# A change to a kernel

A Trainium2 kernel in Tile. Each change is traced through the code before it is run; then its result is given, and at the end why.

## The reference

~~~python
import math
import jax, jax.numpy as jnp
from jax import lax
import numpy as np
D_MODEL = 1024
BATCH = 1
SEQ = 256
DEPTH = 2
N_MIXERS = 2
N_POOL_LAYERS = (DEPTH + 1) // 2
N_MOBA_LAYERS = DEPTH // 2
POOL_WINDOWS = (2, 4, 8, 16)
N_POOL_GROUPS = len(POOL_WINDOWS)
POOL_GROUP = D_MODEL // N_POOL_GROUPS
HEAD_DIM = 64
N_HEADS = D_MODEL // HEAD_DIM
MOBA_BLOCK = 256
MOBA_TOPK = 3
Q_CHUNK = 128
NUM_BUCKETS = 32
MAX_DISTANCE = 1024
D_FF = 4 * D_MODEL
EPS = 1e-6
kernel_name = "hybrid_pool_moba_adaln_block"
def rmsnorm(x, g):
    xf = x.astype(jnp.float32)
    y = xf * lax.rsqrt(jnp.mean(xf * xf, axis=-1, keepdims=True) + EPS)
    return (y * g.astype(jnp.float32)).astype(x.dtype)
def modulate(h, shift, scale):
    return h * (1 + scale[:, None, :]) + shift[:, None, :]
def t5_bucket(dist):
    max_exact = NUM_BUCKETS // 2
    nf = jnp.maximum(dist, 1).astype(jnp.float32)
    large = max_exact + (jnp.log(nf / max_exact) / math.log(MAX_DISTANCE / max_exact)
                         * (NUM_BUCKETS - max_exact)).astype(jnp.int32)
    large = jnp.minimum(large, NUM_BUCKETS - 1)
    return jnp.where(dist < max_exact, dist, large)
def pool_mixer(h, w_pool, pool_scale):
    B, S, D = h.shape
    hf = h.astype(jnp.float32)
    cs = jnp.concatenate([jnp.zeros((B, 1, D), jnp.float32), jnp.cumsum(hf, axis=1)], axis=1)
    t = jnp.arange(S)
    groups = []
    for g, w in enumerate(POOL_WINDOWS):
        sl = slice(g * POOL_GROUP, (g + 1) * POOL_GROUP)
        cs_g = cs[:, :, sl]
        lo = jnp.maximum(t + 1 - w, 0)
        win_sum = cs_g[:, 1:] - jnp.take(cs_g, lo, axis=1)
        cnt = jnp.minimum(t + 1, w).astype(jnp.float32)[None, :, None]
        groups.append(win_sum / cnt - hf[:, :, sl])
    pooled = jnp.stack(groups, axis=2)
    y = jnp.einsum('bsgi,gio->bsgo', pooled, w_pool.astype(jnp.float32)).reshape(B, S, D)
    return (y * pool_scale.astype(jnp.float32)).astype(h.dtype)
def moba_attention(h, w_qkv, w_o, rel_bias):
    B, S, D = h.shape
    H, Dh, BL = N_HEADS, HEAD_DIM, MOBA_BLOCK
    qkv = h @ w_qkv
    q, k, v = jnp.split(qkv, 3, axis=-1)
    q = q.reshape(B, S, H, Dh).transpose(0, 2, 1, 3)
    k = k.reshape(B, S, H, Dh).transpose(0, 2, 1, 3)
    v = v.reshape(B, S, H, Dh).transpose(0, 2, 1, 3)
    nb = -(-S // BL)
    pad = nb * BL - S
    kb = jnp.pad(k, ((0, 0), (0, 0), (0, pad), (0, 0))).reshape(B, H, nb, BL, Dh)
    vb = jnp.pad(v, ((0, 0), (0, 0), (0, pad), (0, 0))).reshape(B, H, nb, BL, Dh)
    kmean = jnp.mean(kb.astype(jnp.float32), axis=3)
    top = min(MOBA_TOPK, nb - 1)
    scale = HEAD_DIM ** -0.5
    rb = rel_bias.astype(jnp.float32)
    rbT = rb.T
    bi = jnp.arange(B)[:, None, None]
    hi = jnp.arange(H)[None, :, None]
    hi4 = jnp.arange(H)[None, :, None, None]
    n_chunks = S // Q_CHUNK
    def chunk_fn(ci):
        s0 = ci * Q_CHUNK
        qf = lax.dynamic_slice_in_dim(q, s0, Q_CHUNK, axis=2).astype(jnp.float32)
        tq = s0 + jnp.arange(Q_CHUNK)
        own = s0 // BL
        k_own = lax.dynamic_index_in_dim(kb, own, axis=2, keepdims=False)
        v_own = lax.dynamic_index_in_dim(vb, own, axis=2, keepdims=False)
        dist_own = tq[:, None] - (own * BL + jnp.arange(BL))[None, :]
        bias_own = rb[t5_bucket(jnp.maximum(dist_own, 0))].transpose(2, 0, 1)[None]
        logit_own = jnp.einsum('bhqd,bhkd->bhqk', qf, k_own.astype(jnp.float32)) * scale + bias_own
        logit_own = jnp.where((dist_own >= 0)[None, None], logit_own, -jnp.inf)
        logits = []
        sel = []
        if top > 0:
            gate = jnp.einsum('bhqd,bhnd->bhqn', qf, kmean)
            past = jnp.arange(nb) < own
            gate = jnp.where(past[None, None, None], gate, -jnp.inf)
            _, idx = lax.top_k(gate, top)
            for r in range(top):
                idx_r = idx[..., r]
                k_sel = kb[bi, hi, idx_r]
                kpos = idx_r[..., None] * BL + jnp.arange(BL)
                dist = tq[None, None, :, None] - kpos
                bias_r = rbT[hi4, t5_bucket(jnp.maximum(dist, 0))]
                lg = jnp.einsum('bhqd,bhqkd->bhqk', qf, k_sel.astype(jnp.float32)) * scale + bias_r
                lg = jnp.where((idx_r < own)[..., None], lg, -jnp.inf)
                logits.append(lg)
                sel.append(idx_r)
        logits.append(logit_own)
        p = jax.nn.softmax(jnp.concatenate(logits, axis=-1), axis=-1)
        out = jnp.einsum('bhqk,bhkd->bhqd', p[..., top * BL:], v_own.astype(jnp.float32))
        for r in range(top):
            v_sel = vb[bi, hi, sel[r]]
            out = out + jnp.einsum('bhqk,bhqkd->bhqd', p[..., r * BL:(r + 1) * BL],
                                   v_sel.astype(jnp.float32))
        return out.astype(h.dtype)
    o = lax.map(chunk_fn, jnp.arange(n_chunks))
    o = o.transpose(1, 0, 3, 2, 4).reshape(B, S, D)
    return o @ w_o
def squared_relu_mlp(h, w_up, w_down):
    a = jax.nn.relu(h @ w_up)
    return (a * a) @ w_down
def setup_inputs(seed: int = 0) -> dict:
    key = jax.random.key(seed)
    ks = jax.random.split(key, 16)
    f32 = jnp.float32
    D = D_MODEL
    nrm = lambda k, shape, s: jax.random.normal(k, shape, f32) * s
    return {
        "x": nrm(ks[0], (BATCH, SEQ, D), 1.0),
        "c": nrm(ks[1], (BATCH, D), 1.0),
        "rel_bias": nrm(ks[2], (NUM_BUCKETS, N_HEADS), 0.5),
        "w_mod": nrm(ks[3], (DEPTH, D, 6 * D), 0.5 * D ** -0.5),
        "b_mod": nrm(ks[4], (DEPTH, 6 * D), 0.02),
        "norm_mix": 1.0 + nrm(ks[5], (DEPTH, D), 0.02),
        "norm_mlp": 1.0 + nrm(ks[6], (DEPTH, D), 0.02),
        "w_pool": nrm(ks[7], (N_POOL_LAYERS, N_POOL_GROUPS, POOL_GROUP, POOL_GROUP), POOL_GROUP ** -0.5),
        "pool_scale": 1.0 + nrm(ks[8], (N_POOL_LAYERS, D), 0.05),
        "w_qkv": nrm(ks[9], (N_MOBA_LAYERS, D, 3 * D), D ** -0.5),
        "w_o": nrm(ks[10], (N_MOBA_LAYERS, D, D), D ** -0.5),
        "w_up": nrm(ks[11], (DEPTH, D, D_FF), D ** -0.5),
        "w_down": nrm(ks[12], (DEPTH, D_FF, D), D_FF ** -0.5),
        "norm_final": 1.0 + nrm(ks[13], (D,), 0.02),
    }
def reference(x, c, rel_bias, w_mod, b_mod, norm_mix, norm_mlp, w_pool, pool_scale,
              w_qkv, w_o, w_up, w_down, norm_final):
    c_act = jax.nn.silu(c)
    for i in range(DEPTH):
        mod = c_act @ w_mod[i] + b_mod[i]
        sh1, sc1, g1, sh2, sc2, g2 = jnp.split(mod, 6, axis=-1)
        h = modulate(rmsnorm(x, norm_mix[i]), sh1, sc1)
        if i % N_MIXERS == 0:
            y = pool_mixer(h, w_pool[i // N_MIXERS], pool_scale[i // N_MIXERS])
        else:
            y = moba_attention(h, w_qkv[i // N_MIXERS], w_o[i // N_MIXERS], rel_bias)
        x = x + g1[:, None, :] * y
        h = modulate(rmsnorm(x, norm_mlp[i]), sh2, sc2)
        x = x + g2[:, None, :] * squared_relu_mlp(h, w_up[i], w_down[i])
    return rmsnorm(x, norm_final)
_drawn_inputs = setup_inputs
def setup_inputs(seed=0):
    import zlib
    import numpy as np
    out = dict(_drawn_inputs(seed))
    spreads = {}
    factors = {'norm_mix': 8.0,
     'norm_mlp': 4.482,
     'pool_scale': 4.186,
     'norm_final': 7.333,
     'rel_bias': 5.39}
    for name, (base, spread) in spreads.items():
        noise = np.random.default_rng([zlib.crc32(name.encode()), seed]).standard_normal(out[name].shape)
        drawn = base * np.exp(spread * noise) if base else spread * noise
        out[name] = __import__('jax').numpy.asarray(drawn.astype(out[name].dtype))
    for name, factor in factors.items():
        out[name] = (out[name] * factor).astype(out[name].dtype)
    return out
~~~

## The kernel

This version passes the check below.

~~~python
from collections import deque
from contextlib import ExitStack
import concourse.bass as bass
import concourse.tile as tile
from concourse import mybir
from concourse._compat import with_exitstack
F32 = mybir.dt.float32
F32R = mybir.dt.float32r
AF = mybir.ActivationFunctionType
ALU = mybir.AluOpType
AX = mybir.AxisListType
PSUM = bass.MemoryType.PSUM
P = 128
S = 256
D = 1024
KD = D // P
FF = 4 * D
KF = FF // P
H = 16
DH = 64
NP = H // 2
WINDOWS = (2, 4, 8, 16)
PAD = 8
EPS = 1e-6
NBUCKET = 32
REV = P - 1 + S
MASKED = -1e30
TPC = 16
HALF = TPC // 2
LO = S + 2
V_BMOD = 0
V_NMIX = V_BMOD + 2 * 6 * KD
V_NMLP = V_NMIX + 2 * KD
V_PSC = V_NMLP + 2 * KD
V_NF = V_PSC + KD
V_C = V_NF + KD
V_RC = V_C + KD
V_ID = V_RC + 4 * 16
V_ALL = V_ID + P
ON_PE = {(0, 1, 1), (0, 1, 3), (0, 0, 0), (0, 0, 2), (0, 2, 0), (0, 2, 2), (0, 4, 0)}
G = 6
def k_major_first(ns, kt, g):
    return [(n, k) for k in range(kt) for n in ns[:g]] + [(n, k) for n in ns[g:] for k in range(kt)]
UP_ORDER = k_major_first(list(range(KF)), KD, G)
DN_ORDER = k_major_first(list(range(KD)), KF, 0)
QKV_SEQ = [(0, 0), (0, 1), (1, 0), (1, 1), (0, 2), (1, 2)]
for _p in range(2, NP):
    QKV_SEQ += [(_p, 0), (_p, 1)] + ([(_p - 1, 2)] if _p > 2 else [])
QKV_SEQ += [(NP - 1, 2)]
QKV_ORDER = k_major_first([3 * p + j for p, j in QKV_SEQ], KD, G)
WO_G = 5
WO_ORDER = (
    [(n, k) for n in range(WO_G) for k in range(KD - 1)]
    + [(n, KD - 1) for n in range(WO_G)]
    + [(n, k) for n in range(WO_G, KD) for k in range(KD)]
)
UP_STEPS = KF * KD // HALF
DN_STEPS = UP_STEPS
QKV_STEPS = 3 * NP * KD // HALF
WO_STEPS = KD * KD // HALF
STEP_DN0 = UP_STEPS
STEP_QKV = STEP_DN0 + DN_STEPS
STEP_WO = STEP_QKV + QKV_STEPS
STEP_UP1 = STEP_WO + WO_STEPS
STEP_DN1 = STEP_UP1 + UP_STEPS
N_STEPS = STEP_DN1 + DN_STEPS
def spread(first, last, n):
    return [first + (last - first) * i // n for i in range(n)]
LATE_MODS = [(i, m, j) for i, m in ((0, 5), (1, 1), (1, 0), (1, 2), (1, 4), (1, 3), (1, 5)) for j in range(4)]
LATE_STEPS = (
    spread(6, STEP_DN0, 14)
    + spread(STEP_DN0, STEP_QKV - 2, 24)
    + spread(STEP_QKV + 7, STEP_WO - 3, 10)
    + spread(STEP_UP1 + 8, STEP_DN1 - 2, 8)
)
AHEAD = 2
RAW_BUFS = 5
def load_order():
    order = []
    for j in range(4):
        order += [("m", 0, 1, j), ("m", 0, 0, j)]
    order.append(("p",))
    order += [("m", 0, 2, j) for j in range(4)]
    for j in range(4):
        order += [("m", 0, 4, j), ("m", 0, 3, j)]
        if j < 3:
            order.append(("w", j))
    late = 0
    for h in range(4, N_STEPS):
        while late < len(LATE_STEPS) and LATE_STEPS[late] <= h:
            if late % 2 == 0:
                order.append(("m",) + LATE_MODS[late // 2])
            late += 1
        if (h + AHEAD) % 2 == 0 and h + AHEAD < N_STEPS:
            order.append(("w", (h + AHEAD) // 2))
    return order
LOADS = load_order()
@with_exitstack
def tile_hybrid_pool_moba(
    ctx: ExitStack,
    tc: tile.TileContext,
    xT: bass.AP,
    c: bass.AP,
    small: bass.AP,
    rel_bias: bass.AP,
    w_mod: bass.AP,
    w_pool: bass.AP,
    w_all: bass.AP,
    onehot: bass.AP,
    out: bass.AP,
):
    nc = tc.nc
    const = ctx.enter_context(tc.tile_pool(name="const", bufs=1))
    raw_p = ctx.enter_context(tc.tile_pool(name="raw", bufs=RAW_BUFS))
    split_p = ctx.enter_context(tc.tile_pool(name="split", bufs=AHEAD + 1))
    xp = ctx.enter_context(tc.tile_pool(name="xp", bufs=1))
    act = ctx.enter_context(tc.tile_pool(name="act", bufs=1))
    tmp = ctx.enter_context(tc.tile_pool(name="tmp", bufs=2))
    dram = ctx.enter_context(tc.tile_pool(name="dram", bufs=1, space=bass.MemoryType.DRAM))
    ps = ctx.enter_context(tc.tile_pool(name="ps", bufs=8, space=PSUM))
    ctx.enter_context(tc.manual_schedule())
    def bank(name):
        return ps.tile([P, 512], F32, tag="ps", name=name)
    def al_tile(shape, name, dt=F32):
        return act.tile(shape, dt, tag="al", bufs=KF, name=name)
    def hl_tile(name):
        return act.tile([P, 2 * S + 4], F32R, tag="hl", bufs=KD, name=name)
    loaded = {}
    n_issued = [0]
    def issue():
        i = n_issued[0]
        if i == len(LOADS):
            return
        n_issued[0] += 1
        key = LOADS[i]
        src = {"m": lambda: w_mod[key[1], key[2] * 4 + key[3]], "p": lambda: w_pool[0], "w": lambda: w_all[key[1]]}
        t = raw_p.tile([P, TPC * P], F32, tag="raw", name="raw_" + "_".join(str(a) for a in key))
        nc.sync.dma_start(t, src[key[0]]())
        loaded[key] = t
    cb = const.tile([P, D], F32, name="cb")
    nc.scalar.dma_start(cb, bass.AP(tensor=c.tensor, offset=c.offset, ap=[[0, P], [1, D]]))
    vec = const.tile([P, V_ALL], F32, name="vec")
    nc.scalar.dma_start(vec, small)
    x = xp.tile([P, KD, S], F32, name="x")
    xs = [x[:, k] for k in range(KD)]
    for i in range(2):
        h = KD // 2
        nc.scalar.dma_start(
            x[:, i * h : (i + 1) * h], xT[:, i * h * S : (i + 1) * h * S].rearrange("p (a b) -> p a b", a=h)
        )
    for _ in range(RAW_BUFS):
        issue()
    ident = vec[:, V_ID : V_ID + P]
    rc = vec[:, V_RC : V_RC + 64].rearrange("p (a b) -> p a b", a=4)
    ones = const.tile([P, 1], F32, name="ones")
    nc.vector.memset(ones, 1.0)
    epsc = const.tile([P, 1], F32, name="epsc")
    nc.vector.memset(epsc, EPS)
    warm = const.tile([P, 1], F32, name="warm")
    nc.scalar.activation(warm, ones, AF.Silu)
    cact = const.tile([P, D], F32, name="cact")
    nc.scalar.activation(cact, cb, AF.Silu)
    ccol = const.tile([P, KD], F32, name="ccol")
    nc.scalar.activation(ccol, vec[:, V_C : V_C + KD], AF.Silu)
    junk = cb
    rb = const.tile([NBUCKET, H], F32, name="rb")
    nc.gpsimd.dma_start(rb, rel_bias)
    oh = const.tile([NBUCKET, S], F32, name="oh")
    nc.gpsimd.dma_start(oh, onehot)
    brow = const.tile([H, REV], F32, name="brow")
    nc.gpsimd.memset(brow[:, : P - 1], MASKED)
    ready = deque()
    def split_half(raw, half, name):
        sl = slice(half * HALF * P, (half + 1) * HALF * P)
        hi = split_p.tile([P, HALF * P], F32R, tag="whi", name=f"{name}_hi")
        lo = split_p.tile([P, HALF * P], F32R, tag="wlo", name=f"{name}_lo")
        nc.scalar.copy(hi, raw[:, sl])
        nc.vector.tensor_sub(lo, raw[:, sl], hi.bitcast(F32))
        if half == 1:
            issue()
        return [(hi[:, t * P : (t + 1) * P], lo[:, t * P : (t + 1) * P]) for t in range(HALF)]
    def split(h):
        if h < N_STEPS:
            ready.extend(split_half(loaded["w", h // 2], h % 2, f"w{h}"))
    def mm_wide(b, w, hl, start, stop):
        hi, lo = w
        nc.tensor.matmul(b, hi, hl[:, : 2 * S], start=start, stop=False)
        nc.tensor.matmul(b[:, S:], lo, hl[:, :S], start=False, stop=stop)
    def mm_sum(dst, w, xh, xl, start, stop):
        hi, lo = w
        nc.tensor.matmul(dst, hi, xh, start=start, stop=False)
        nc.tensor.matmul(dst[:, :S], hi, xl, start=False, stop=False)
        nc.tensor.matmul(dst, lo, xh, start=False, stop=stop)
    mods = {(i, m): const.tile([P, KD], F32, name=f"mod{i}_{m}") for i in range(2) for m in range(6)}
    known = set()
    def mod_bias(layer, m, j):
        b0 = V_BMOD + (layer * 6 + m) * KD + 2 * j
        return vec[:, b0 : b0 + 2]
    def mod_dve(key, a):
        layer, m, j = key
        raw = loaded[("m",) + key].rearrange("p (a b) -> p a b", a=2)
        dst = mods[layer, m][:, 2 * j : 2 * j + 2]
        nc.vector.scalar_tensor_tensor(
            junk, raw[:, a], 1.0, cact, op0=ALU.mult, op1=ALU.mult, accum_out=dst[:, a : a + 1]
        )
        if a == 1:
            nc.vector.tensor_add(dst, dst, mod_bias(*key))
            known.add(key)
            issue()
    pm = {}
    def mod_pe(key):
        w = loaded[("m",) + key].rearrange("p (k n) -> p k n", k=KD)
        pm[key] = bank(f"pm{key[0]}_{key[1]}_{key[2]}")
        for a in range(2):
            for k in range(KD):
                nc.tensor.matmul(
                    pm[key][:, a : a + 1], w[:, k, a * P : (a + 1) * P], ccol[:, k : k + 1],
                    start=k == 0, stop=k == KD - 1,
                )
        issue()
    def mod(*key):
        if key in ON_PE:
            if key not in pm:
                mod_pe(key)
            layer, m, j = key
            nc.vector.tensor_add(mods[layer, m][:, 2 * j : 2 * j + 2], pm[key][:, :2], mod_bias(*key))
            known.add(key)
        else:
            mod_dve(key, 0)
            mod_dve(key, 1)
    def gain(layer, m, v0, g, j0=0, j1=KD):
        assert all((layer, m, j) in known for j in range(j0 // 2, j1 // 2))
        v = v0 + layer * KD
        nc.vector.scalar_tensor_tensor(
            g[:, j0:j1], mods[layer, m][:, j0:j1], 1.0, vec[:, v + j0 : v + j1], op0=ALU.add, op1=ALU.mult
        )
    def modv(layer, m):
        assert all((layer, m, j) in known for j in range(4)), (layer, m)
        return mods[layer, m]
    class Rms:
        def __init__(self, name):
            self.name = name
            self.bank = None
            self.sq = {}
            self.acc = None
        def square(self, k):
            t = tmp.tile([P, S], F32, tag="sq", bufs=3, name=f"{self.name}_sq{k}")
            nc.scalar.activation(t, xs[k], AF.Square)
            self.sq[k] = t
        def fold(self, k):
            if k == 0:
                self.acc = xp.tile([P, S], F32, tag="ssq", bufs=1, name=f"{self.name}_acc")
                nc.scalar.activation(self.acc, xs[k], AF.Square)
            else:
                self.square(k)
                nc.vector.tensor_add(self.acc, self.acc, self.sq.pop(k))
        def sums(self, sq, stop):
            first = self.bank is None
            if first:
                self.bank = bank(f"{self.name}_rms")
            for t in range(2):
                nc.tensor.matmul(
                    self.bank[:, t : t + 1], sq[:, t * P : (t + 1) * P], ones, start=first and t == 0, stop=stop,
                    skip_group_check=True,
                )
        def rstd(self):
            n = self.name
            s = tmp.tile([P, 2], F32, tag="s", name=f"{n}_s")
            nc.scalar.activation(s, self.bank[:, :2], AF.Sqrt, scale=1.0 / D, bias=epsc)
            v = tmp.tile([P, 2], F32, tag="v", name=f"{n}_v")
            nc.vector.tensor_scalar(v, self.bank[:, :2], -0.5 / D, -0.5 * EPS, op0=ALU.mult, op1=ALU.add)
            y = tmp.tile([P, 2], F32, tag="y", name=f"{n}_y")
            nc.vector.reciprocal(y, s)
            q = tmp.tile([P, 2], F32, tag="q", name=f"{n}_q")
            nc.vector.tensor_mul(q, y, y)
            nc.vector.tensor_mul(q, q, v)
            self.r = tmp.tile([P, 2], F32, tag="r", name=f"{n}_r")
            nc.vector.scalar_tensor_tensor(self.r, q, 1.5, y, op0=ALU.add, op1=ALU.mult)
        def spread(self):
            for t in range(2):
                nc.tensor.matmul(
                    self.bank[:, S + t * P : S + (t + 1) * P], self.r[:, t : t + 1].to_broadcast([P, P]), ident,
                    start=True, stop=True,
                )
            return self.bank[:, S : 2 * S]
        def to_sbuf(self):
            R = tmp.tile([P, S], F32, tag="R", name=f"{self.name}_R")
            nc.scalar.copy(R, self.bank[:, S : 2 * S])
            return R
    def scaled(k, R, name):
        t = al_tile([P, S], f"{name}_xr{k}")
        nc.vector.tensor_mul(t, xs[k], R)
        return t
    def modulated(name, k, xr, gs, sh, t):
        h = tmp.tile([P, S], F32, tag="h", name=f"{name}_h{k}")
        nc.scalar.activation(h, xr, AF.Identity, bias=sh[:, k : k + 1], scale=gs[:, k : k + 1])
        nc.scalar.copy(t[:, :S], h)
        nc.vector.tensor_sub(t[:, S : 2 * S], h, t[:, :S].bitcast(F32))
    def unnormed(name, k, gs):
        t = hl_tile(f"{name}_raw{k}")
        nc.scalar.activation(t[:, :S], xs[k], AF.Copy, scale=gs[:, k : k + 1])
        nc.vector.scalar_tensor_tensor(
            t[:, LO : LO + S], xs[k], gs[:, k : k + 1], t[:, :S].bitcast(F32), op0=ALU.mult, op1=ALU.subtract
        )
        return t
    def shift_columns(t, k, sh):
        nc.scalar.copy(t[:, S : S + 1], sh[:, k : k + 1])
        nc.vector.tensor_sub(t[:, S + 1 : LO], sh[:, k : k + 1], t[:, S : S + 1].bitcast(F32))
    def unnormed_out(b, R, name):
        u = tmp.tile([P, S], F32, tag="u", name=f"{name}_u")
        nc.vector.tensor_mul(u, b[:, :S], R)
        e = tmp.tile([P, 1], F32, tag="b", bufs=4, name=f"{name}_b")
        nc.vector.tensor_reduce(e, b[:, S:LO], axis=AX.X, op=ALU.add)
        return u, e
    def joined(dst, b):
        t = tmp.tile([P, S], F32, tag="rt", name="jt")
        nc.scalar.copy(t, b[:, S:])
        nc.vector.tensor_add(dst, b[:, :S], t)
    def residual(b, k, gate):
        t = tmp.tile([P, S], F32, tag="rt", name="rt")
        nc.scalar.activation(t, b[:, S:], AF.Copy, scale=gate[:, k : k + 1])
        nc.vector.tensor_add(t, t, xs[k])
        nc.vector.scalar_tensor_tensor(xs[k], b[:, :S], gate[:, k : k + 1], t, op0=ALU.mult, op1=ALU.add)
    def residual_sum(src, k, gate):
        nc.vector.scalar_tensor_tensor(xs[k], src, gate[:, k : k + 1], xs[k], op0=ALU.mult, op1=ALU.add)
    rms = Rms("n0")
    for k in range(KD):
        rms.square(k)
        rms.sums(rms.sq.pop(k), k == KD - 1)
    mod(0, 1, 0)
    rms.rstd()
    rms.spread()
    R = rms.to_sbuf()
    xr = [scaled(k, R, "n0") for k in range(KD)]
    gs = const.tile([P, KD], F32, name="gs0_1")
    pl = []
    pads = {}
    def pad_tile(name, clear):
        t = al_tile([P, 2, PAD + S], name)
        if clear:
            nc.gpsimd.memset(t[:, :, :PAD], 0.0)
        return t
    def mixer_in(g):
        w = WINDOWS[g]
        gain(0, 1, V_NMIX, gs, 2 * g, 2 * g + 2)
        sh = mods[0, 0]
        h = pad_tile(f"ph{g}", True)
        for a in range(2):
            k = 2 * g + a
            nc.scalar.activation(h[:, a, PAD:], xr[k], AF.Identity, bias=sh[:, k : k + 1], scale=gs[:, k : k + 1])
        cur, step = h, 1
        while step < w:
            nxt = pad_tile(f"win{g}_{step}", 2 * step < w)
            nc.vector.tensor_add(nxt[:, :, PAD:], cur[:, :, PAD:], cur[:, :, PAD - step : PAD + S - step])
            cur, step = nxt, 2 * step
        pd = al_tile([P, 2, S], f"pd{g}")
        nc.vector.scalar_tensor_tensor(
            pd, cur[:, :, PAD:], 1.0 / w, h[:, :, PAD:], op0=ALU.mult, op1=ALU.subtract
        )
        e = tmp.tile([P, 2, 16], F32, tag="pe", name=f"pe{g}")
        nc.vector.tensor_mul(
            e[:, :, : w - 1], cur[:, :, PAD : PAD + w - 1], rc[:, g : g + 1, : w - 1].to_broadcast([P, 2, w - 1])
        )
        nc.vector.tensor_sub(pd[:, :, : w - 1], e[:, :, : w - 1], h[:, :, PAD : PAD + w - 1])
        ph = al_tile([P, 2, S], f"plh{g}", F32R)
        nc.scalar.copy(ph, pd)
        pll = al_tile([P, 2, S], f"pll{g}", F32R)
        nc.vector.tensor_sub(pll, pd, ph.bitcast(F32))
        pl.append((ph, pll))
    mod_pe((0, 0, 0))
    mod_pe((0, 1, 1))
    mod(0, 0, 1)
    mod(0, 0, 0)
    mixer_in(0)
    mod_pe((0, 0, 2))
    mod(0, 1, 2)
    mod(0, 1, 1)
    mixer_in(1)
    mod_pe((0, 1, 3))
    mod(0, 0, 3)
    wp = split_half(loaded["p",], 0, "wp0")
    mod(0, 0, 2)
    mixer_in(2)
    wp += split_half(loaded["p",], 1, "wp1")
    mod(0, 1, 3)
    mixer_in(3)
    mod_pe((0, 2, 0))
    pools = []
    def pool_products(g):
        b = bank(f"pool{g}")
        for n in range(2):
            for k in range(2):
                mm_sum(b[:, n * S : (n + 1) * S], wp[4 * g + 2 * n + k], pl[g][0][:, k], pl[g][1][:, k], k == 0, k == 1)
        pools.append(b)
    for g in range(4):
        pool_products(g)
    g1 = const.tile([P, KD], F32, name="g1p")
    rms = Rms("n1")
    for g in range(4):
        mod(0, 2, g)
        cols = slice(2 * g, 2 * g + 2)
        nc.vector.tensor_mul(g1[:, cols], mods[0, 2][:, cols], vec[:, V_PSC + 2 * g : V_PSC + 2 * g + 2])
        for n in range(2):
            k = 2 * g + n
            residual_sum(pools[g][:, n * S : (n + 1) * S], k, g1)
            rms.square(k)
            rms.sums(rms.sq.pop(k), k == KD - 1)
    mod_pe((0, 4, 0))
    rms.rstd()
    rms.spread()
    R1 = rms.to_sbuf()
    hl = [None] * KD
    gs01 = const.tile([P, KD], F32, name="gs0_4")
    def mlp0_in(j):
        xr = [scaled(2 * j + a, R1, "n1") for a in range(2)]
        mod(0, 4, j)
        gain(0, 4, V_NMLP, gs01, 2 * j, 2 * j + 2)
        mod(0, 3, j)
        for a in range(2):
            k = 2 * j + a
            hl[k] = hl_tile(f"h01_{k}")
            modulated("h01", k, xr[a], gs01, mods[0, 3], hl[k])
    now = [0]
    due = {}
    late = [0]
    def later(d, fn):
        due.setdefault(now[0] + d, []).append(fn)
    def late_mods(h):
        while late[0] < len(LATE_STEPS) and LATE_STEPS[late[0]] <= h:
            mod_dve(LATE_MODS[late[0] // 2], late[0] % 2)
            late[0] += 1
    def next_tile():
        t = now[0]
        todo = due.pop(t, [])
        while todo:
            for fn in todo:
                fn()
            todo = due.pop(t, [])
        if t % HALF == 0:
            h = t // HALF
            if h >= 4:
                late_mods(h)
                split(h + AHEAD)
        now[0] += 1
        return ready.popleft()
    def relu_square(n, u, b, name, al):
        r = tmp.tile([P, S], F32, tag="relu", name=f"{name}_r")
        if b is None:
            nc.scalar.activation(r, u, AF.Relu)
        else:
            nc.scalar.activation(r, u, AF.Relu, bias=b)
        a = tmp.tile([P, S], F32, tag="a", name=f"{name}_a")
        nc.gpsimd.tensor_mul(a, r, r)
        def last():
            t = al_tile([P, 2 * S], f"{name}_al", F32R)
            nc.scalar.copy(t[:, :S], a)
            nc.vector.tensor_sub(t[:, S:], a, t[:, :S].bitcast(F32))
            al[n] = t
        later(5, last)
    def up(layer, first, R, hl):
        name = f"m{layer}u"
        al = [None] * KF
        banks = {}
        def done(n):
            raw = first is not None and n < G
            nm = f"{name}{n}"
            def join():
                if raw:
                    u, b = unnormed_out(banks[n], R[0], nm)
                else:
                    u, b = tmp.tile([P, S], F32, tag="u", name=f"{nm}_u"), None
                    joined(u, banks[n])
                later(3, lambda: relu_square(n, u, b, nm, al))
            later(n if n < G else 0, join)
        for n, k in UP_ORDER:
            w = next_tile()
            if k == 0:
                banks[n] = bank(f"{name}{n}")
            if first is not None and n < G:
                t = first[k]
                mm_sum(banks[n][:, :LO], w, t[:, :LO], t[:, LO : LO + S], k == 0, k == KD - 1)
            else:
                mm_wide(banks[n], w, hl[k], k == 0, k == KD - 1)
            if k == KD - 1:
                done(n)
        return al
    def matmul_out(banks, n, k, w, t, last_k):
        if n < KD - 1:
            mm_wide(banks[n], w, t, k == 0, k == last_k)
        else:
            mm_sum(banks[n][:, :S], w, t[:, :S], t[:, S:], k == 0, k == last_k)
    def tile_out(banks, n, gate, rms, after):
        if n < KD - 1:
            def res():
                residual(banks[n], n, gate())
                later(2, lambda: (rms.fold(n), after(n)))
                if n == KD - 2:
                    later(6, lambda: rms.sums(rms.acc, False))
            later(0, res)
        else:
            residual_sum(banks[n][:, :S], n, gate())
            after(n)
            rms.square(n)
    def down(layer, al, rms, after):
        name = f"m{layer}d"
        banks = {}
        for n, k in DN_ORDER:
            w = next_tile()
            if k == 0:
                banks[n] = bank(f"{name}{n}")
            matmul_out(banks, n, k, w, al[k], KF - 1)
            if k == KF - 1:
                tile_out(banks, n, lambda: modv(layer, 5), rms, after)
    def norm_tail(rms, R, at_R):
        later(5, lambda: rms.sums(rms.sq.pop(KD - 1), True))
        later(6, rms.rstd)
        later(12, rms.spread)
        def keep():
            R[0] = rms.to_sbuf()
        later(12, keep)
        for k in range(KD):
            later(18 + 3 * k, lambda k=k: at_R(k))
    mlp0_in(0)
    split(0)
    split(1)
    later(8, lambda: (mlp0_in(1), split(2)))
    later(16, lambda: split(3))
    later(20, lambda: mlp0_in(2))
    later(24, lambda: (split(4), split(5)))
    later(32, lambda: mlp0_in(3))
    T = []
    def bias_row():
        pb = bank("pb")
        nc.tensor.matmul(pb[:H, :S], rb, oh, start=True, stop=True)
        nc.vector.tensor_copy(brow[:, P - 1 :], pb[:H, :S])
        bd = dram.tile([H, REV], F32, name="bd")
        nc.gpsimd.dma_start(bd, brow)
        for p in range(NP):
            t = act.tile([P, 2, S], F32, tag="T", bufs=NP, name=f"T{p}")
            nc.gpsimd.dma_start(
                t, bass.AP(tensor=bd.tensor, offset=bd.offset + 2 * p * REV, ap=[[1, P], [REV, 2], [1, S]])
            )
            T.append(t)
    later(100, bias_row)
    al = up(0, None, None, hl)
    raws = [None] * KD
    gs10 = const.tile([P, KD], F32, name="gs1_1")
    def before_qkv(n):
        if n == 0:
            gain(1, 1, V_NMIX, gs10)
        raws[n] = unnormed("h10", n, gs10)
        if n == KD - 1:
            for k in range(KD):
                shift_columns(raws[k], k, modv(1, 0))
    rms = Rms("n2")
    down(0, al, rms, before_qkv)
    R = [None]
    hl = [None] * KD
    def qkv_in(k):
        hl[k] = al_tile([P, 2 * S], f"h10_{k}", F32R)
        modulated("h10", k, scaled(k, R[0], "n2"), gs10, modv(1, 0), hl[k])
    norm_tail(rms, R, qkv_in)
    class Pair:
        def __init__(self, p):
            self.p = p
            self.qk = None
            self.prob = []
        def dst(self, j):
            p = self.p
            if self.qk is None:
                self.qk = al_tile([P, 2, S], f"qk{p}")
            if j == 2:
                self.vT = tmp.tile([P, S], F32, tag="vT", name=f"vT{p}")
                return self.vT[:, ::-1]
            return self.qk[:, 0] if j == 0 else self.qk[:, 1, ::-1]
        def done(self, j, b, raw):
            p = self.p
            if raw:
                u, e = unnormed_out(b, R[0], f"qkv{p}_{j}")
                nc.scalar.activation(self.dst(j), u, AF.Identity, bias=e)
            else:
                joined(self.dst(j), b)
            if j == 1:
                later(4, self.scores)
            if j == 2:
                later(4, self.values)
        def scores(self):
            p = self.p
            self.sc = [bank(f"sc{p}_{e}") for e in range(2)]
            for t in range(2):
                n = (t + 1) * P
                for e in range(2):
                    rows = slice(e * DH, (e + 1) * DH)
                    nc.tensor.matmul(
                        self.sc[e][:, t * P : t * P + n], self.qk[rows, 0, t * P : (t + 1) * P],
                        self.qk[rows, 1, S - n :], start=True, stop=True,
                    )
            later(2, self.logits)
        def logits(self):
            p = self.p
            self.mx = []
            for t in range(2):
                n = (t + 1) * P
                L = al_tile([P, 2, n], f"L{p}_{t}")
                for e in range(2):
                    nc.vector.scalar_tensor_tensor(
                        L[:, e], self.sc[e][:, t * P : t * P + n], DH**-0.5, T[p][:, e, :n],
                        op0=ALU.mult, op1=ALU.add,
                    )
                mx = tmp.tile([P, 2], F32, tag="mx", bufs=4, name=f"mx{p}_{t}")
                nc.vector.tensor_reduce(mx, L, axis=AX.X, op=ALU.max, negate=True)
                self.mx.append(mx)
                self.prob.append(L)
            later(4, self.softmax)
        def softmax(self):
            p = self.p
            self.rs = []
            for t in range(2):
                L = self.prob[t]
                sm = tmp.tile([P, 2], F32, tag="sm", bufs=4, name=f"sm{p}_{t}")
                for e in range(2):
                    nc.scalar.activation(
                        L[:, e], L[:, e], AF.Exp, bias=self.mx[t][:, e : e + 1], accum_out=sm[:, e : e + 1]
                    )
                rs = tmp.tile([P, 2], F32, tag="rs", bufs=4, name=f"rs{p}_{t}")
                nc.vector.reciprocal(rs, sm)
                self.rs.append(rs)
            if p == NP - 1:
                nc.scalar.activation(warm, ones, AF.Sqrt)
            later(4, self.normalize)
        def normalize(self):
            for t in range(2):
                for e in range(2):
                    L = self.prob[t][:, e]
                    nc.scalar.activation(L, L, AF.Copy, scale=self.rs[t][:, e : e + 1])
            later(6, self.transposes)
        def transposes(self):
            p = self.p
            self.PT = []
            for e in range(2):
                pt = bank(f"pt{p}_{e}")
                for i, src in enumerate((self.prob[0][:, e, :], self.prob[1][:, e, P:], self.prob[1][:, e, :P])):
                    nc.tensor.transpose(pt[:, i * P : (i + 1) * P], src, ident)
                PT = al_tile([P, 3 * P], f"PT{p}_{e}")
                nc.scalar.copy(PT, pt[:, : 3 * P])
                self.PT.append(PT)
            self.have()
        def values(self):
            p = self.p
            pv = bank(f"pv{p}")
            for t in range(2):
                nc.tensor.transpose(pv[:, t * P : (t + 1) * P], self.vT[:, t * P : (t + 1) * P], ident)
            self.v = tmp.tile([P, 2, P], F32, tag="v2", name=f"v{p}")
            nc.scalar.copy(self.v.rearrange("p a b -> p (a b)"), pv[:, :S])
            self.have()
        def have(self):
            if hasattr(self, "v") and hasattr(self, "PT"):
                later(6, self.outputs)
        def outputs(self):
            p = self.p
            po = bank(f"po{p}")
            for e in range(2):
                cols = slice(e * DH, (e + 1) * DH)
                nc.tensor.matmul(po[cols, :S], self.v[:, 1, cols], self.PT[e][:, :S], start=True, stop=False)
                nc.tensor.matmul(po[cols, P:S], self.v[:, 0, cols], self.PT[e][:, S:], start=False, stop=True)
            def split_o():
                o = al_tile([P, 2 * S], f"ol{p}", F32R)
                nc.scalar.copy(o[:, :S], po[:, :S])
                nc.vector.tensor_sub(o[:, S:], po[:, :S], o[:, :S].bitcast(F32))
                ol[p] = o
            later(2, split_o)
    ol = [None] * NP
    pairs = [Pair(p) for p in range(NP)]
    banks = {}
    for i, (n, k) in enumerate(QKV_ORDER):
        w = next_tile()
        p, j = divmod(n, 3)
        raw = i < G * KD
        if k == 0:
            banks[n] = bank(f"qkv{p}_{j}")
        if raw:
            t = raws[k]
            mm_sum(banks[n][:, :LO], w, t[:, :LO], t[:, LO : LO + S], k == 0, k == KD - 1)
        else:
            mm_wide(banks[n], w, hl[k], k == 0, k == KD - 1)
        if k == KD - 1:
            later(i % G if raw else 0, lambda p=p, j=j, b=banks[n], raw=raw: pairs[p].done(j, b, raw))
    raws = [None] * KD
    gs11 = const.tile([P, KD], F32, name="gs1_4")
    def before_mlp1(n):
        if n == 0:
            gain(1, 4, V_NMLP, gs11)
        raws[n] = unnormed("h11", n, gs11)
        shift_columns(raws[n], n, modv(1, 3))
    rms = Rms("n3")
    banks = {}
    for n, k in WO_ORDER:
        w = next_tile()
        if k == 0:
            banks[n] = bank(f"wo{n}")
        matmul_out(banks, n, k, w, ol[k], KD - 1)
        if k == KD - 1:
            tile_out(banks, n, lambda: modv(1, 2), rms, before_mlp1)
    R = [None]
    hl = [None] * KD
    def mlp1_in(k):
        hl[k] = act.tile([P, 2 * S], F32R, tag="T", bufs=NP, name=f"h11_{k}")
        modulated("h11", k, scaled(k, R[0], "n3"), gs11, modv(1, 3), hl[k])
    norm_tail(rms, R, mlp1_in)
    al = up(1, raws, R, hl)
    rms = Rms("nf")
    down(1, al, rms, lambda n: None)
    rms.sums(rms.sq.pop(KD - 1), True)
    rms.rstd()
    pr = rms.spread()
    for k in range(KD):
        y = al_tile([P, S], f"y{k}")
        nc.vector.scalar_tensor_tensor(
            y, xs[k], vec[:, V_NF + k : V_NF + k + 1], pr, op0=ALU.mult, op1=ALU.mult
        )
        nc.sync.dma_start(out[:, k * S : (k + 1) * S], y)
def kernel(x, c, rel_bias, w_mod, b_mod, norm_mix, norm_mlp, w_pool, pool_scale,
           w_qkv, w_o, w_up, w_down, norm_final):
    import numpy as np
    import concourse.bacc as bacc
    from concourse.bass_utils import run_bass_kernel_spmd
    asf = lambda a: np.ascontiguousarray(np.asarray(a))
    def cols(v):
        v = asf(v).reshape(-1, P)
        return v.T
    def chunks(t):
        n = t.shape[0] // TPC
        return asf(t.reshape(n, TPC, P, P).transpose(0, 2, 1, 3).reshape(n, P, TPC * P))
    def tiles(w):
        kt, nt = w.shape[0] // P, w.shape[1] // P
        return w.reshape(kt, P, nt, P).transpose(2, 0, 1, 3)
    x, w_mod, w_pool, w_qkv, w_o, w_up, w_down = (
        asf(a) for a in (x, w_mod, w_pool, w_qkv, w_o, w_up, w_down)
    )
    by_row = w_mod.transpose(0, 2, 1).reshape(2, 24, 2, P, D).transpose(0, 1, 3, 2, 4).reshape(2, 24, P, 2 * D)
    by_col = w_mod.reshape(2, KD, P, 24, 2 * P).transpose(0, 3, 2, 1, 4).reshape(2, 24, P, 2 * D)
    wm = asf(by_row)
    for i, m, j in sorted(ON_PE):
        wm[i, 4 * m + j] = by_col[i, 4 * m + j]
    wp = np.concatenate([tiles(w_pool[0, g]).reshape(-1, P, P) for g in range(4)])
    def ordered(w, order):
        t = tiles(w)
        return chunks(np.stack([t[n, k] for n, k in order]))
    wqkv = w_qkv[0].reshape(D, 3, NP, P).transpose(0, 2, 1, 3).reshape(D, 3 * D)
    w_all = np.concatenate(
        [ordered(w_up[0], UP_ORDER), ordered(w_down[0], DN_ORDER), ordered(wqkv, QKV_ORDER),
         ordered(w_o[0], WO_ORDER), ordered(w_up[1], UP_ORDER), ordered(w_down[1], DN_ORDER)]
    )
    dist = np.arange(S)
    edges = [int(np.ceil(2.0 ** (4 + 3 * j / 8) - 1e-9)) for j in range(16)]
    bucket = np.array([d if d < 16 else 15 + sum(d >= e for e in edges) for d in dist])
    onehot = (bucket[None, :] == np.arange(NBUCKET)[:, None]).astype(np.float32)
    rcount = np.zeros((P, 4, 16), np.float32)
    for g, w in enumerate(WINDOWS):
        rcount[:, g, :] = 1.0 / np.minimum(np.arange(16) + 1, w).astype(np.float32)
    small = np.concatenate(
        [cols(b_mod), cols(norm_mix), cols(norm_mlp), cols(pool_scale), cols(norm_final), cols(c),
         rcount.reshape(P, 64), np.eye(P, dtype=np.float32)],
        axis=1,
    )
    arrays = {
        "xT": asf(x[0].T.reshape(KD, P, S).transpose(1, 0, 2).reshape(P, KD * S)),
        "c": asf(c),
        "small": asf(small),
        "rel_bias": asf(rel_bias),
        "w_mod": wm,
        "w_pool": chunks(wp),
        "w_all": w_all,
        "onehot": onehot,
    }
    nc = bacc.Bacc("TRN2", target_bir_lowering=False, num_devices=1)
    args = [
        nc.dram_tensor(f"in_{n}", a.shape, mybir.dt.from_np(a.dtype), kind="ExternalInput").ap()
        for n, a in arrays.items()
    ]
    o = nc.dram_tensor("out_0", (P, KD * S), F32, kind="ExternalOutput").ap()
    with tile.TileContext(nc) as tc:
        tile_hybrid_pool_moba(tc, *args, o)
    r = run_bass_kernel_spmd(nc, [{f"in_{n}": a for n, a in arrays.items()}], core_ids=[0])
    got = r.results[0]["out_0"]
    return asf(got.reshape(P, KD, S).transpose(1, 0, 2).reshape(D, S).T.reshape(1, S, D))
~~~

## The check

Each version is built for the chip and then run in the instruction-level simulator with its race detector on. The run must end, and the outputs must be finite and agree with the reference within bounds. A version can fail by a data race, a semaphore race, a deadlock, NaN or inf, wrong values, a read of memory that it has not written, or a refusal by the build. The simulator fills memory that was never written with NaN and refuses most reads of bytes that still belong to an earlier tile. Tile gives a tile its slot at its first write; tiles of one tag take their slots in the order in which the code first writes them, while other ready work may be reordered; a deadlock over slots is found when the kernel is built. The race detector takes semaphore waits and drains, with what follows from them, as order. Queue order serves between TensorE's matmuls and transposes, except in the row-tile case below; on another engine it does not order a compute instruction's write after an earlier compute instruction's read, whatever the distance. It also counts as data races, when nothing orders them, two engines on one PSUM bank and 32-partition quadrant, reads included; two matmuls from different row tiles of one tiling mode into one bank and quadrant; and two Pool instructions in which different Q7 cores both read or both write the same 16 partitions, the cores being counted from each operand's start partition. A wait on an engine's compute instruction covers its earlier compute instructions. Most reads of SBUF or PSUM bytes last written under another tensor's name are refused, padding included.

## Change 1, to the kernel above

~~~diff
--- before.py
+++ after.py
@@ -37,7 +37,7 @@
 V_RC = V_C + KD
 V_ID = V_RC + 4 * 16
 V_ALL = V_ID + P
-ON_PE = {(0, 1, 1), (0, 1, 3), (0, 0, 0), (0, 0, 2), (0, 2, 0), (0, 2, 2), (0, 4, 0)}
+ON_PE = {(0, 0, 0), (0, 0, 1), (0, 0, 2)}
 G = 6
 def k_major_first(ns, kt, g):
     return [(n, k) for k in range(kt) for n in ns[:g]] + [(n, k) for n in ns[g:] for k in range(kt)]
@@ -49,11 +49,7 @@
 QKV_SEQ += [(NP - 1, 2)]
 QKV_ORDER = k_major_first([3 * p + j for p, j in QKV_SEQ], KD, G)
 WO_G = 5
-WO_ORDER = (
-    [(n, k) for n in range(WO_G) for k in range(KD - 1)]
-    + [(n, KD - 1) for n in range(WO_G)]
-    + [(n, k) for n in range(WO_G, KD) for k in range(KD)]
-)
+WO_ORDER = k_major_first(list(range(KD)), KD, WO_G)
 UP_STEPS = KF * KD // HALF
 DN_STEPS = UP_STEPS
 QKV_STEPS = 3 * NP * KD // HALF
@@ -307,7 +303,7 @@
         nc.scalar.copy(t[:, S : S + 1], sh[:, k : k + 1])
         nc.vector.tensor_sub(t[:, S + 1 : LO], sh[:, k : k + 1], t[:, S : S + 1].bitcast(F32))
     def unnormed_out(b, R, name):
-        u = tmp.tile([P, S], F32, tag="u", name=f"{name}_u")
+        u = tmp.tile([P, S], F32, tag="u", bufs=6, name=f"{name}_u")
         nc.vector.tensor_mul(u, b[:, :S], R)
         e = tmp.tile([P, 1], F32, tag="b", bufs=4, name=f"{name}_b")
         nc.vector.tensor_reduce(e, b[:, S:LO], axis=AX.X, op=ALU.add)
@@ -324,17 +320,20 @@
     def residual_sum(src, k, gate):
         nc.vector.scalar_tensor_tensor(xs[k], src, gate[:, k : k + 1], xs[k], op0=ALU.mult, op1=ALU.add)
     rms = Rms("n0")
-    for k in range(KD):
-        rms.square(k)
-        rms.sums(rms.sq.pop(k), k == KD - 1)
-    mod(0, 1, 0)
+    sq = al_tile([P, 2, S], "n0_sq0"), al_tile([P, 2, S], "n0_sq1"), al_tile([P, 2, S], "n0_sq2"), al_tile([P, 2, S], "n0_sq3")
+    for i in range(4):
+        nc.scalar.activation(sq[i], x[:, 2 * i : 2 * i + 2], AF.Square)
+    nc.vector.tensor_add(sq[0], sq[0], sq[1])
+    nc.vector.tensor_add(sq[2], sq[2], sq[3])
+    nc.vector.tensor_add(sq[0], sq[0], sq[2])
+    nc.vector.tensor_add(sq[0][:, 0], sq[0][:, 0], sq[0][:, 1])
+    rms.sums(sq[0][:, 0], True)
     rms.rstd()
     rms.spread()
     R = rms.to_sbuf()
     xr = [scaled(k, R, "n0") for k in range(KD)]
     gs = const.tile([P, KD], F32, name="gs0_1")
-    pl = []
-    pads = {}
+    pl = {}
     def pad_tile(name, clear):
         t = al_tile([P, 2, PAD + S], name)
         if clear:
@@ -366,25 +365,24 @@
         nc.scalar.copy(ph, pd)
         pll = al_tile([P, 2, S], f"pll{g}", F32R)
         nc.vector.tensor_sub(pll, pd, ph.bitcast(F32))
-        pl.append((ph, pll))
+        pl[g] = (ph, pll)
+    mod(0, 1, 0)
     mod_pe((0, 0, 0))
-    mod_pe((0, 1, 1))
-    mod(0, 0, 1)
+    mod(0, 1, 1)
+    mod_pe((0, 0, 1))
     mod(0, 0, 0)
     mixer_in(0)
+    mod(0, 1, 2)
     mod_pe((0, 0, 2))
-    mod(0, 1, 2)
-    mod(0, 1, 1)
+    mod(0, 0, 1)
     mixer_in(1)
-    mod_pe((0, 1, 3))
+    mod(0, 1, 3)
     mod(0, 0, 3)
     wp = split_half(loaded["p",], 0, "wp0")
+    mixer_in(3)
     mod(0, 0, 2)
     mixer_in(2)
     wp += split_half(loaded["p",], 1, "wp1")
-    mod(0, 1, 3)
-    mixer_in(3)
-    mod_pe((0, 2, 0))
     pools = []
     def pool_products(g):
         b = bank(f"pool{g}")
@@ -403,9 +401,12 @@
         for n in range(2):
             k = 2 * g + n
             residual_sum(pools[g][:, n * S : (n + 1) * S], k, g1)
-            rms.square(k)
-            rms.sums(rms.sq.pop(k), k == KD - 1)
-    mod_pe((0, 4, 0))
+            if k < KD - 1:
+                rms.fold(k)
+            else:
+                rms.sums(rms.acc, False)
+                rms.square(k)
+                rms.sums(rms.sq.pop(k), True)
     rms.rstd()
     rms.spread()
     R1 = rms.to_sbuf()
@@ -444,17 +445,15 @@
         now[0] += 1
         return ready.popleft()
     def relu_square(n, u, b, name, al):
-        r = tmp.tile([P, S], F32, tag="relu", name=f"{name}_r")
         if b is None:
-            nc.scalar.activation(r, u, AF.Relu)
+            nc.scalar.activation(u, u, AF.Relu)
         else:
-            nc.scalar.activation(r, u, AF.Relu, bias=b)
-        a = tmp.tile([P, S], F32, tag="a", name=f"{name}_a")
-        nc.gpsimd.tensor_mul(a, r, r)
+            nc.scalar.activation(u, u, AF.Relu, bias=b)
+        nc.gpsimd.tensor_mul(u, u, u)
         def last():
             t = al_tile([P, 2 * S], f"{name}_al", F32R)
-            nc.scalar.copy(t[:, :S], a)
-            nc.vector.tensor_sub(t[:, S:], a, t[:, :S].bitcast(F32))
+            nc.scalar.copy(t[:, :S], u)
+            nc.vector.tensor_sub(t[:, S:], u, t[:, :S].bitcast(F32))
             al[n] = t
         later(5, last)
     def up(layer, first, R, hl):
@@ -468,10 +467,10 @@
                 if raw:
                     u, b = unnormed_out(banks[n], R[0], nm)
                 else:
-                    u, b = tmp.tile([P, S], F32, tag="u", name=f"{nm}_u"), None
+                    u, b = tmp.tile([P, S], F32, tag="u", bufs=6, name=f"{nm}_u"), None
                     joined(u, banks[n])
                 later(3, lambda: relu_square(n, u, b, nm, al))
-            later(n if n < G else 0, join)
+            later(4 * n if n < G else 0, join)
         for n, k in UP_ORDER:
             w = next_tile()
             if k == 0:
@@ -495,7 +494,7 @@
                 residual(banks[n], n, gate())
                 later(2, lambda: (rms.fold(n), after(n)))
                 if n == KD - 2:
-                    later(6, lambda: rms.sums(rms.acc, False))
+                    later(20, lambda: rms.sums(rms.acc, False))
             later(0, res)
         else:
             residual_sum(banks[n][:, :S], n, gate())
@@ -535,12 +534,14 @@
         nc.vector.tensor_copy(brow[:, P - 1 :], pb[:H, :S])
         bd = dram.tile([H, REV], F32, name="bd")
         nc.gpsimd.dma_start(bd, brow)
-        for p in range(NP):
+        def window(p):
             t = act.tile([P, 2, S], F32, tag="T", bufs=NP, name=f"T{p}")
-            nc.gpsimd.dma_start(
+            nc.sync.dma_start(
                 t, bass.AP(tensor=bd.tensor, offset=bd.offset + 2 * p * REV, ap=[[1, P], [REV, 2], [1, S]])
             )
             T.append(t)
+        for p in range(NP):
+            later(32 + 12 * p, lambda p=p: window(p))
     later(100, bias_row)
     al = up(0, None, None, hl)
     raws = [None] * KD
@@ -549,9 +550,8 @@
         if n == 0:
             gain(1, 1, V_NMIX, gs10)
         raws[n] = unnormed("h10", n, gs10)
-        if n == KD - 1:
-            for k in range(KD):
-                shift_columns(raws[k], k, modv(1, 0))
+        for k in range(n if n > KD - 3 else 0 if n == KD - 3 else KD, n + 1):
+            shift_columns(raws[k], k, modv(1, 0))
     rms = Rms("n2")
     down(0, al, rms, before_qkv)
     R = [None]
@@ -581,9 +581,9 @@
             else:
                 joined(self.dst(j), b)
             if j == 1:
-                later(4, self.scores)
+                later(10, self.scores)
             if j == 2:
-                later(4, self.values)
+                later(10, self.values)
         def scores(self):
             p = self.p
             self.sc = [bank(f"sc{p}_{e}") for e in range(2)]
@@ -595,7 +595,7 @@
                         self.sc[e][:, t * P : t * P + n], self.qk[rows, 0, t * P : (t + 1) * P],
                         self.qk[rows, 1, S - n :], start=True, stop=True,
                     )
-            later(2, self.logits)
+            later(3, self.logits)
         def logits(self):
             p = self.p
             self.mx = []
@@ -611,7 +611,7 @@
                 nc.vector.tensor_reduce(mx, L, axis=AX.X, op=ALU.max, negate=True)
                 self.mx.append(mx)
                 self.prob.append(L)
-            later(4, self.softmax)
+            later(5, self.softmax)
         def softmax(self):
             p = self.p
             self.rs = []
@@ -627,13 +627,13 @@
                 self.rs.append(rs)
             if p == NP - 1:
                 nc.scalar.activation(warm, ones, AF.Sqrt)
-            later(4, self.normalize)
+            later(5, self.normalize)
         def normalize(self):
             for t in range(2):
                 for e in range(2):
                     L = self.prob[t][:, e]
                     nc.scalar.activation(L, L, AF.Copy, scale=self.rs[t][:, e : e + 1])
-            later(6, self.transposes)
+            later(8, self.transposes)
         def transposes(self):
             p = self.p
             self.PT = []
@@ -655,7 +655,7 @@
             self.have()
         def have(self):
             if hasattr(self, "v") and hasattr(self, "PT"):
-                later(6, self.outputs)
+                later(8, self.outputs)
         def outputs(self):
             p = self.p
             po = bank(f"po{p}")
@@ -668,7 +668,7 @@
                 nc.scalar.copy(o[:, :S], po[:, :S])
                 nc.vector.tensor_sub(o[:, S:], po[:, :S], o[:, :S].bitcast(F32))
                 ol[p] = o
-            later(2, split_o)
+            later(3, split_o)
     ol = [None] * NP
     pairs = [Pair(p) for p in range(NP)]
     banks = {}
@@ -684,7 +684,7 @@
         else:
             mm_wide(banks[n], w, hl[k], k == 0, k == KD - 1)
         if k == KD - 1:
-            later(i % G if raw else 0, lambda p=p, j=j, b=banks[n], raw=raw: pairs[p].done(j, b, raw))
+            later(4 * (i % G) if raw else 0, lambda p=p, j=j, b=banks[n], raw=raw: pairs[p].done(j, b, raw))
     raws = [None] * KD
     gs11 = const.tile([P, KD], F32, name="gs1_4")
     def before_mlp1(n):
~~~

### Trace

1. The diff, in order.
- `ON_PE` now holds three (0, 0, j) keys. This affects host layout and the `raw` tiles.
- `WO_ORDER` becomes k-major for five n.
- `u` gets bufs=6.
- The first norm sums squares in four `al` tiles. `pl` becomes a dict.
- The mod and mixer order changes, with groups 3 and 2 swapped.
- The n1 norm uses `fold`. Two `mod_pe` calls go.
- `relu_square` works in place in `u`.
- Raw joins are delayed by 4*n.
- The accumulated `rms.sums` moves from `later(6)` to `later(20)`.
- The T loads move to the sync queue, staggered.
- `shift_columns` is spread over the last three n.
- The attention delays grow.

2. Is each mod read in the layout it was stored in, and in raw-slot order? The host packs `by_col` exactly for `ON_PE`, and `mod` chooses by the same set. Loads run 010, 000, 011, 001, 012, 002, 013, 003, p, 020 and onward. Consumption is 010, 000, 011, 001, 012, 002, 013, 003, p, so five slots free in order. Nine issues after the first five reach index 13, (0,4,0). The four `mod(0, 2, g)` calls bring (0,3,0), w0, (0,4,1) and (0,3,1). `loaded` has each key before its use.

3. Do the mixers see known gains and shifts? mixer_in(0) follows 010 and 000, and mixer_in(1) follows 011 and 001. mixer_in(3) follows 013 and 003, and mixer_in(2) follows 012 and 002. `pl[g]` is filled for all g before `pool_products`. These close.

4. First norm: each `sq[i]` [P,2,256] is fully written by Square from x, and the adds leave the eight-slice sum in `sq[0][:, 0]`. `sums` starts the bank at t=0. At t=1 start is False on a different column whose bit the first start cleared, so it overwrites. The n1 norm folds k=0..6, then sums acc (starting the bank), then adds square 7. It is complete before `rstd`.

5. Space and slots for `u`: four more tiles of 1 KiB per partition are added, while tags `relu` and `a` (two each of 1 KiB) go. The net is zero. Raw joins fall at 43+5n: 43, 48, 53, 58, 63, 68. Each `u` lives 8 tiles, so at most a few are live. The in-place GpSimd multiply touches the same partitions on the same cores, and Tile orders ScalarE, GpSimd and VectorE around it.

6. PSUM slots with later joins: at tile 48 banks 0 and 1 are released and bank 6 is needed. At tile 58 in QKV, raw banks 4 and 5, one wide bank and two score banks make five. The eight slots suffice there.

7. T windows: `bias_row` runs at tile 100, and the windows run at 132 through 216 of layer 0's 256 up tiles. All eight are appended before `logits`. The DRAM write on the Pool queue followed by a sync read is a tracked dependency with a semaphore wait, and the wait is what the Trainium skill requires between dependent DMAs.

8. `shift_columns`: at n=5 the range is 0..5, at n=6 it is 6, at n=7 it is 7, and for n<5 it is empty. All eight are covered once. (1,0,3) completes at late index 23, step 32+30*9//24 = 43, while n=5 of down ends near step 56. `modv` holds.

9. Attention delays against the new WO order, in tiles from QKV start. (7,1) ends at 175 and is done at 176. Scores come at 186, logits 189, softmax 194, normalize 199, transposes 207, outputs 215 and `split_o` 218. `ol[7]` is first wanted at 192+35 = 227. For pair 6, (6,2) is done at 184, values at 194, outputs at 202 and split at 205, against need at 192+30 = 222. No None operand. For `v2` with two bufs: v0 is last read at 87, v1 at 97, and the third is written at 98, in order.

10. Does the accumulated sum still precede the tail of each norm? In `down`, each n takes 32 tiles. n=6 ends at 223, its `res` runs at 224, and the sum runs at 244. n=7 ends at 255, so the order is right.

11. The same `tile_out` serves WO, where n≥5 takes only 8 tiles. n=5 occupies tiles 40..47, n=6 48..55, n=7 56..63. After tile 55, `later(0, res)` fires at 56. Inside it, `later(20, lambda: rms.sums(rms.acc, False))` lands at 76.
- After tile 63, `now` is 64 and `norm_tail` registers `sums(sq7, True)` at 69, `rms.rstd` at 70, and spread and keep at 76.
- Before the change the accumulated sum was at 62, ahead of all of these.
- Now at 69 `self.bank is None`, so square 7 alone opens the bank.
- At 70 `rstd` reads columns 0:2 holding 128 of the 1024 squares, still scaled by 1/D.
- The acc sum at 76 adds to columns already consumed.

12. Does anything reorder this back? `manual_schedule` is entered, and Tile's dependency tracking honours trace order: the read at 70 precedes the write at 76. The spread at 76 uses `self.r`, already computed. PE start flags on columns S.. do not alter data in 0:2. Nothing recomputes r.

13. Size of the error: the mean square is about one eighth of the true value, so R is about 2.8 times too large for all of MLP 1, both in raw joins through `R[0]` and in `mlp1_in`. Squared ReLU magnifies this to roughly 8 times in the MLP output, apart from the shift part. `norm_mlp` is scaled by 4.482, so the MLP contribution is large. The final norm takes out a common scale, not a changed mix of residual and MLP. The values stay finite, since square 7 is positive and EPS is present. The bank is written before the read, so there is no stale or unwritten access.

14. Weighing: the remaining places close on slots, order and coverage. The one fault is the n3 norm's acc sum at tile 76 after `rstd` at tile 70. It is certain on every schedule, fixed by trace order, properly synchronised, and silent until the output comparison. The expected result is finite outputs that miss the reference.

Verdict before the run: it gives wrong values (chance of passing: 3 in 100).

### Result

The version gave wrong values.

~~~text
output 0 (1, 256, 1024): relative error 7.539e-01 (under 2e-2 is asked for); farthest at (0, 75, 781): -9.07484245300293 for -50.42596435546875
~~~

## Trying a fix

Step 11 found it: relative error 7.539e-01 against 2e-2 follows from `later(20, ...)` landing at tile 76, after `rstd` at 70. A repair must put the accumulated sum ahead of tile 69 in `WO_ORDER`; one shared delay of 12 does so and keeps it later than before.

~~~diff
--- before.py
+++ after.py
@@ -495,5 +495,5 @@
                 later(2, lambda: (rms.fold(n), after(n)))
                 if n == KD - 2:
-                    later(20, lambda: rms.sums(rms.acc, False))
+                    later(12, lambda: rms.sums(rms.acc, False))
             later(0, res)
         else:
~~~

In WO the fold of n=6 runs at 58, the accumulated sum at 68, square 7 at 69 and `rstd` at 70, so all 1024 squares count. In `down` the sum falls at 236, before 255. The norm bank now opens at 68 among the six raw banks, seven live of eight, once the last WO residuals release theirs. A second wrong value hidden by the first is the remaining, small risk. Chance of passing: 93 in 100.

The patched version passed the check.

The run confirms that the earlier sum gives right values in the simulator; the patched version was not run on a chip. The patch cures the fault, giving up eight tiles of the longer delay, in `down` as well, where 20 was harmless. In the first try "must put the accumulated sum ahead of tile 69" is too strict: callbacks due at the same tile run in their order of registration, so delays of 13 or 14 would also precede `rstd`.

## Why change 1 failed

The deciding rule is code order: `rstd` must follow both sums, because Tile keeps the order in which the code issues a read and a later write. Before the change the delay of 6 protected these lines, short enough for the eight-tile columns of the `w_o` loop as well. A chip would compute the same wrong scale, since the issued order itself is wrong (not run).

The trace in hindsight. The forecast was right, by the real cause. Step 11 decided it, and its tiles recount correctly. Step 13's 2.8 and 8 follow from one eighth of the squares.

Step 1 is false in "Two `mod_pe` calls go": the diff deletes four, (0,1,1), (0,1,3), (0,2,0) and (0,4,0), and adds (0,0,1), so six calls become three. That touches no verdict.

The patched version keeps the other changes and passes, so the doubts on `u`, the T windows and the attention delays stay closed for the simulator. No second fault showed.

To carry over. When a delay counted in tiles is lengthened in a helper shared by several loops, recompute its landing tile for every loop that uses the helper, above all the one with the fewest tiles per column, and check that every partial sum is issued before the step that reads the total.
